# A change to a kernel

A Trainium2 kernel in raw Bass. Each change is traced through the code before it is run; then its result is given, and at the end why.

## The inputs

From the reference program:

~~~python
D_MODEL = 1024
BATCH = 1
SEQ = 512
DEPTH = 1
HEAD_DIM = 64
SCALE = HEAD_DIM ** -0.5
EPS = 1e-6
NEG = -1e30
DIL_PAIRS = ((128, 1), (512, 4), (2048, 16))
N_DIL_GROUPS = len(DIL_PAIRS)
HEADS_A = 8
WIDTH_A = N_DIL_GROUPS * HEADS_A * HEAD_DIM
OUT_A = HEADS_A * HEAD_DIM
ROT_DIM_A = HEAD_DIM // 4
THETA_PARTIAL = 500000.0
HEADS_B_Q = 8
HEADS_B_KV = 2
WIDTH_B_Q = HEADS_B_Q * HEAD_DIM
WIDTH_B_KV = HEADS_B_KV * HEAD_DIM
OUT_B = WIDTH_B_Q
Q_BLOCK = 128
GRID_W = 64
THETA_AXIAL = 10000.0
N_BRANCHES = 2
IN_COLS = 3 * WIDTH_A + WIDTH_B_Q + 2 * WIDTH_B_KV + N_BRANCHES * D_MODEL
N_EXPERTS = 32
TOP_K = 4
D_FF = 1024
SWIGLU_LIMIT = 7.0
SWIGLU_ALPHA = 1.702
EXPERT_BLOCK = 128
DEPTH_2 = 2
CHUNK = 64
NEG_INF = -1e30
N_BRANCH = 3
BR_WIDTH = 512
SGU_BLOCK = 128
SGU_GROUPS = 8
SGU_GROUP_DIM = BR_WIDTH // SGU_GROUPS
MLA_HEADS = 8
MLA_NOPE = 64
MLA_ROPE = 32
MLA_V = 64
MLA_QK = MLA_NOPE + MLA_ROPE
MLA_Q_RANK = 256
MLA_KV_RANK = 128
ROPE_BASE = 10000.0
def setup_inputs(seed=0):
    out = dict(first_inputs(seed))
    for name, value in second_inputs(seed + 1).items():
        if name != "x":
            out[name + "_2"] = value
    return out
def setup_inputs(seed=0):
    import zlib
    import numpy as np
    out = dict(_drawn_inputs(seed))
    spreads = {}
    factors = {'b_gate': 6.055,
     'kn_a': 4.745,
     'qn_b': 3.036,
     'b_gate_up': 3.193,
     'b_down': 3.562,
     'sgu_ln_b_2': 5.314,
     'mla_q_norm_g_2': 5.081,
     'mla_kv_norm_g_2': 3.425}
    for name, (base, spread) in spreads.items():
        noise = np.random.default_rng([zlib.crc32(name.encode()), seed]).standard_normal(out[name].shape)
        drawn = base * np.exp(spread * noise) if base else spread * noise
        out[name] = __import__('jax').numpy.asarray(drawn.astype(out[name].dtype))
    for name, factor in factors.items():
        out[name] = (out[name] * factor).astype(out[name].dtype)
    return out
~~~

## The kernel

This version passes the check below. Parts that the changes do not touch are left out, as marked.

~~~python
from contextlib import ExitStack
import numpy as np
import concourse.bass as bass
from concourse import mybir
P = 128
S = 512
TT = S // P
D = 1024
E = 64
EPS = 1e-6
NEG = -1e30
ATT_SCALE = E ** -0.5
DILATIONS = ((128, 1), (512, 4), (2048, 16))
# ... lines 14 to 20 stand in the diff
BF16 = mybir.dt.bfloat16
I32 = mybir.dt.int32
U32 = mybir.dt.uint32
ALU = mybir.AluOpType
ACT = mybir.ActivationFunctionType
AX = mybir.AxisListType
def rope_tables(dim, theta, pos):
    half = dim // 2
    inv = (theta ** (-(np.arange(half, dtype=np.float32) / np.float32(half)))).astype(np.float32)
    ang = pos.astype(np.float32)[:, None] * inv[None, :]
    c, s = np.cos(ang).astype(np.float32), np.sin(ang).astype(np.float32)
    return np.concatenate([c, c], 1), np.concatenate([-s, s], 1)
def tiled(a):
    return a.reshape(TT, P, -1).transpose(1, 0, 2).reshape(P, -1)
def window_masks():
    t = np.arange(S)
    ok = []
    for window, dil in DILATIONS:
        d = t[None, :] - t[:, None]
        ok.append((d % dil == 0) & (np.abs(d) <= (window // (2 * dil)) * dil))
    cols = []
    for i in range(TT):
        r = slice(i * P, (i + 1) * P)
        lo, hi = near(i)
        cols.append(np.concatenate([ok[2][r], ok[1][r], ok[0][r, lo * P:hi * P]], 1))
    return np.where(np.concatenate(cols, 1), 0.0, NEG).astype(np.float32)
# ... lines 47 to 51 left out
def constant_parts():
    t = np.arange(S)
    r = np.arange(P)
    ca, sa = rope_tables(16, 500000.0, t)
    rc, rs = rope_tables(32, 10000.0, t // GRID_W)
    cc, cs = rope_tables(32, 10000.0, t % GRID_W)
    cm, sm = rope_tables(32, 10000.0, t)
    chunk = np.where((r[None, :] // 64) <= (r[:, None] // 64), 0.0, NEG)
    parts = [
        ("ident", np.eye(P)), ("ropeA_c", tiled(ca)), ("ropeA_s", tiled(sa)),
        ("ropeB_c", tiled(np.concatenate([rc, cc], 1))), ("ropeB_s", tiled(np.concatenate([rs, cs], 1))),
        ("ropeM_c", tiled(cm)), ("ropeM_s", tiled(sm)),
# ... lines 64 to 70 stand in the diff
    return [(n, np.ascontiguousarray(a, dtype=np.float32)) for n, a in parts]
class At(dict):
    def of(self, name):
        return self.get(name, 0)
    def step(self, by, times=1):
        for k, v in by.items():
            self[k] = self.of(k) + times * v
    def inside(self, i, by):
        c = At(self)
        for k, v in by.items():
            c[k] = self.of(k) + i * v
        return c
def build(nc, A, out):
    ctx = ExitStack()
    with ctx:
        consts = constant_parts()
# ... lines 87 to 93 stand in the diff
        CO = {}
        for n, a in consts:
            CO[n] = off
            off += a.shape[1]
        NCONST = off - CON
        GAINS = off
        off += 512
        MASKA = off
        MW = sum(width_a(i) for i in range(TT))
# ... lines 103 to 107 left out
        QST = PTS + 1536
        SM = QST + 1536
        GROW = SM + 1024
        KST = GROW
        BIG = GROW + 1536
        LB = BIG + 6144
        VST = [SM + 256, SM + 512]
        VST3 = [SM + 256, BIG + 25600]
        assert VST3[1] + 768 <= 53200, (BIG, LB)
        def v(o, n, p=P, p0=0):
            return AR[p0:p0 + p, o:o + n]
        def v2(o, a, b, p=P, p0=0):
            return AR[p0:p0 + p, o:o + a * b].rearrange("p (a b) -> p a b", a=a)
        def v3(o, a, b, c, p=P, p0=0):
            return AR[p0:p0 + p, o:o + a * b * c].rearrange("p (a b c) -> p a b c", a=a, b=b)
        def dyn(o, n, p=P, p0=0):
            return AR[p0:p0 + p, bass.ds(o, n)]
        ident = v(CO["ident"], P)
        x3 = v2(X, TT, D)
        hT = v2(HT, 8, S)
        Wh = [v2(W, 4, 512), v2(W + 2048, 4, 512)]
        names = ("const_in mask_in grow_in norm_sq norm_ms norm_sd norm_h tr tr_free "
# ... lines 130 to 145 stand in the diff
        def apart(eng, count):
            if not isinstance(count, int):
                eng.sem_inc(SEM["seen"])
        V, AC, G, PE = nc.vector, nc.scalar, nc.gpsimd, nc.tensor
        ENG = {"pe": PE, "act": AC, "dve": V, "pool": G}
        def fence(who, eng, c):
            ENG[who].drain().then_inc(SEM[who + "_done"], 1)
            for other in ("pe", "act", "dve", "pool"):
                if other != who:
# ... lines 155 to 210 left out
        def dense_sp(sp, c, k, src):
            T = c.of("T") + k
            for h in range(2):
                for dst, s_ in [src(h)]:
# ... lines 215 to 220 left out
                    sp.dma_start(dst, s_).then_inc(SEM["w0_in" if h == 0 else "w1_in"], 16)
        def dense_pe(pe, c, k, lhsT, kt, ncols, before=None, moving=None):
            T = c.of("T") + k
            for h in range(2):
                pe.wait_ge(SEM["w0_in" if h == 0 else "w1_in"], 16 * T + 16)
# ... lines 226 to 251 left out
        def rows(ap2d, kt, h, c0, ncols):
            src = ap2d.rearrange("(k p) n -> p k n", p=P)[:, h * (kt // 2):(h + 1) * (kt // 2), bass.ds(c0, ncols)]
            return Wh[h][:, 0:kt // 2, 0:ncols], src
        def norm_stage(gain, HB, want_h2=False):
            ss = v(SM, 4)
            sd = v(SM + 4, 4)
            hb = v2(HB, TT, D)
            def sp_(sp, c):
                sp_after(sp, c)
                sp.dma_start(v(GROW, D), gain(c).partition_broadcast(P)).then_inc(SEM["grow_in"], 16)
                if want_h2:
                    sp.wait_ge(SEM["norm_h"], up(c.of("norm_h") + 4))
                    apart(sp, c.of("norm_h") + 4)
                    sp.dma_start(H2D.rearrange("(t p) d -> p t d", p=P), hb).then_inc(SEM["h2_out"], 16)
# ... lines 266 to 278 left out
            def dve_(dve, c):
                def mean(tt):
# ... lines 281 to 283 left out
                    V.tensor_scalar(m, m, 1.0 / D, EPS, ALU.mult, ALU.add).then_inc(SEM["norm_ms"], 1)
                dve.wait_ge(SEM["grow_in"], 16 * c.of("grow") + 16)
# ... lines 286 to 306 left out
        def rotate(dst, src, tc, ts, nh, nb, half, paired=False):
# ... lines 308 to 310 left out
            V.tensor_tensor(cu, src, tc.unsqueeze(1).to_broadcast([P, nh, w]), ALU.mult)
            s5 = src.rearrange("p h (b j e) -> p h b j e", b=nb, j=2)
            t4 = ts.rearrange("p (b j e) -> p b j e", b=nb, j=2)
            for b in range(nb):
                for j in range(2):
                    V.tensor_tensor(cv[:, :, b, j], s5[:, :, b, 1 - j],
                                    t4[:, b, j].unsqueeze(1).to_broadcast([P, nh, half]), ALU.mult)
            V.drain()
            cv3 = v(QST + 512, nh * w).rearrange("p (h b) -> p h b", h=nh)
            if paired:
# ... lines 321 to 323 left out
                return V.tensor_tensor(to, by(cu), by(cv3), ALU.add)
            return V.tensor_tensor(dst, cu, cv3, ALU.add)
        def qk_tile(k, cfg, prev):
# ... lines 327 to 334 left out
            def act_(act, c):
                for tt in range(TT):
# ... lines 337 to 348 left out
                    AC.activation(v(SM + 16 + 8 * tt, nh), v(SM + 16 + 8 * tt, nh), ACT.Sqrt).then_inc(SEM["qk_sd"], 1)
            def dve_(dve, c):
                for tt in range(TT):
                    ms = v(SM + 16 + 8 * tt, nh)
# ... lines 353 to 355 left out
                    V.tensor_reduce(ms, SQ[tt][:, 0:nh * E].rearrange("p (h e) -> p h e", h=nh), AX.X, ALU.add)
                    V.drain()
                    V.tensor_scalar(ms, ms, 1.0 / E, EPS, ALU.mult, ALU.add).then_inc(SEM["qk_ms"], 1)
# ... lines 359 to 362 left out
                    V.tensor_tensor(st, st, ms.unsqueeze(2).to_broadcast([P, nh, E]), ALU.mult)
                    V.drain()
                    V.tensor_tensor(st, st, cfg["gain"](c, k).unsqueeze(1).to_broadcast([P, nh, E]), ALU.mult)
# ... lines 366 to 372 left out
        QKT, VA, QBT, KBT, VB, OA, OB = (BIG + o for o in (0, 12288, 18432, 20480, 20992, 21504, 23552))
        w_in = A["w_in"]
        RA = (1, 8, CO["ropeA_c"], CO["ropeA_s"])
        RB = (2, 16, CO["ropeB_c"], CO["ropeB_s"])
# ... lines 377 to 394 left out
        def constants():
            def sp_(sp, c):
                sp.dma_start(x3, A["x"].rearrange("b (t p) d -> p (b t) d", p=P)).then_inc(SEM["const_in"], 16)
                sp.dma_start(v(CON, NCONST), A["consts"]).then_inc(SEM["const_in"], 16)
                sp.dma_start(v(GAINS, 512), A["qk_gains"].partition_broadcast(P)).then_inc(SEM["const_in"], 16)
                sp.dma_start(v(RVAL, 16).bitcast(I32), A["assignment"]).then_inc(SEM["mask_in"], 16)
                sp.dma_start(v(MASKA, MW // 2).bitcast(BF16), A["masks"]).then_inc(SEM["mask_in"], 16)
            def any_(eng, c):
                eng.wait_ge(SEM["const_in"], 48)
            return Stage({}, sp=sp_, pe=any_, act=any_, dve=any_, pool=any_)
        def project_first():
# ... lines 406 to 443 left out
            def v_dve(dve, c):
                dve.wait_ge(SEM["mask_in"], 32)
            return heads, Stage({"T": 3}, sp=v_sp, pe=v_pe, act=v_act, dve=v_dve)
        def attention(a):
            Gn, npairs, wide = a["groups"], a["pairs"], a.get("wide")
            KC = {"u": 8, "g": 8 * Gn, "staged": 2, "bias": 1 if a.get("sp") else 0}
            def prob(x):
                return (SC, SC + 1536, W, W + 2048)[x % 4] if wide else SC + 512 * (x % 4)
# ... lines 452 to 459 left out
            def negmax(x):
                return v(SM + 128 + x % 4, 1)
            def rowsum(x):
                return v(SM + 132 + x % 4, 1)
# ... lines 464 to 472 left out
            def pe_(pe, c0):
# ... lines 474 to 483 left out
                def T(c, x):
                    u, g = c.of("u"), c.of("g")
                    nt = a["W"](x % TT) // P
# ... lines 487 to 495 left out
                def body(c, p, final):
                    u, g = c.of("u"), c.of("g")
                    for x in range(8):
                        _, s, i = place(p, x)
                        nt = a["W"](i) // P
# ... lines 501 to 523 left out
            def act_(act, c0):
                def exp(c, p, x):
                    w = a["W"](x % TT)
# ... lines 527 to 531 left out
                def copy_T(c, x):
                    u, g = c.of("u"), c.of("g")
                    w = a["W"](x % TT)
# ... lines 535 to 554 left out
            def dve_(dve, c0):
                def top(c, p, x):
                    pp, s, i = place(p, x)
                    w = a["W"](i)
# ... lines 559 to 565 left out
                    m = v(SM + 136 + x % 4, 1)
                    sc = PS[:, bank(x):bank(x) + 3].rearrange("p a b -> p (a b)")[:, 0:w]
                    V.tensor_tensor_reduce(out=v(prob(x), w), in0=sc, in1=a["mask"](s, i), scale=1.0,
                                           scalar=-3e38, op0=ALU.add, op1=ALU.max, accum_out=m)
                    V.drain()
                    V.tensor_scalar(negmax(x), m, -a["scale"], None, ALU.mult).then_inc(SEM["sm"], 1)
                def norm(c, p, x):
                    dve.wait_ge(SEM["p_rdy"], up(c.of("u") + x + 1))
                    apart(dve, c.of("u"))
                    r = v(SM + 140 + x % 4, 1)
                    V.reciprocal(r, rowsum(x))
                    V.drain()
                    pr = v(prob(x), a["W"](x % TT))
# ... lines 579 to 627 left out
        def bring_tiles(dst, at, stride):
            src = dyn(at, TT * stride).rearrange("p (k n) -> p k n", k=TT)[:, :, 0:E]
# ... lines 630 to 634 left out
        def attention_first():
# ... lines 636 to 656 left out
            dilated = attention({"groups": 3, "wide": True, "pairs": 4, "scale": ATT_SCALE, "W": width_a,
# ... lines 658 to 660 left out
            grouped = attention({"groups": 1, "pairs": 4, "scale": ATT_SCALE, "W": lambda i: S,
# ... lines 662 to 666 left out
                                 "mask": lambda s, i: v(CO["zeros"], S)})
# ... lines 668 to 693 left out
        def merge_stage(B, nbr, yT, w_branch, w_gate, gate_bias, gb_at):
# ... lines 695 to 699 left out
            def sp_(sp, c0):
                sp_after(sp, c0)
                sp.dma_start(v(gb_at, nbr * D), gate_bias(c0).partition_broadcast(P)).then_inc(SEM["gb_in"], 16)
# ... lines 703 to 728 left out
            def dve_(dve, c0):
                V.memset(v(base, 4096), 0.0)
                V.drain()
                dve.wait_ge(SEM["gb_in"], 16 * c0.of("gb") + 16)
                apart(dve, 16 * c0.of("gb") + 16)
                with dve.Fori(0, 2) as n:
                    c = c0.inside(n, KC)
                    for b in range(nbr):
                        def logits(tt):
                            dve.wait_ge(SEM["mm"], up(unit(c, 2 * b + 1, tt)))
                            apart(dve, unit(c, 2 * b + 1, tt))
                            V.tensor_tensor(v(GS + 512 * tt, 512), PS[:, tt], dyn(gb_at + b * D + n * 512, 512),
                                            ALU.add).then_inc(SEM["ev"], 1)
                            V.drain().then_inc(SEM["sig_in"], 1)
                        def apply(tt):
# ... lines 744 to 751 left out
                            V.tensor_tensor(m, m, g, ALU.add).then_inc(SEM["applied"], 1)
# ... lines 753 to 769 left out
        def out_stage(mT, w_out):
            sp_, pe_ = out_products(mT, w_out)
            def dve_(dve, c0):
                with dve.Fori(0, 2) as n:
                    c = c0.inside(n, {"T": 1})
                    for tt in range(TT):
                        dve.wait_ge(SEM["mm"], up(unit(c, 0, tt)))
                        apart(dve, unit(c, 0, tt))
                        xs = dyn(X + tt * D + n * 512, 512)
                        V.tensor_tensor(xs, xs, PS[:, tt], ALU.add).then_inc(SEM["ev"], 1)
            return Stage({"T": 2}, sp=sp_, pe=pe_, dve=dve_)
        R = SC
# ... lines 782 to 788 stand in the diff
            oh = v2(R + 256, 16, NE)
            M = v2(R + 768, TT, NE)
            tmp = v2(R + 896, 16, NE)
            posd = v2(R + 1408, TT, NE)
            Gm = v2(R + 1536, TT, NE)
            addrf = v(R + 1664, 16)
# ... lines 795 to 801 stand in the diff
                sp.dma_start(sent, A["nobody"]).then_inc(SEM["slot_in"], 16)
                sp.dma_start(v(BT, 512), A["b_gate_up_T"]).then_inc(SEM["slot_in"], 16)
                sp.wait_ge(SEM["slot_in"], 64)
                sp.dma_start(LIST.rearrange("(p n) o -> p (n o)", p=P), sent).then_inc(SEM["list_in"], 16)
            def pe_(pe, c):
                pe.wait_ge(SEM["slot_in"], 64)
                for tt in range(TT):
                    for k in range(8):
                        last = PE.matmul(PS[:, 0, tt * NE:(tt + 1) * NE], hT[:, k, tt * P:(tt + 1) * P],
                                         v2(WR, 8, NE)[:, k], start=(k == 0), stop=(k == 7))
                last.then_inc(SEM["logit_mm"], 1)
                pe.wait_ge(SEM["sel_rdy"], up(1))
                for tt in range(TT):
                    for q in range(tt + 1):
                        PE.matmul(PS[:, 1, tt * NE:(tt + 1) * NE], v(CO["ones"] if q < tt else CO["before"], P),
                                  M[:, q], start=(q == 0), stop=(q == tt))
                for q in range(TT):
                    last = PE.matmul(PS[:, 2, 0:NE], v(CO["ones"], P), M[:, q], start=(q == 0), stop=(q == TT - 1))
                last.then_inc(SEM["pos_mm"], 1)
                pe.wait_ge(SEM["gmat_rdy"], up(1))
                for tt in range(TT):
                    last = PE.transpose(PS[0:NE, 3, tt * P:(tt + 1) * P], Gm[:, tt], ident)
                last.then_inc(SEM["logit_mm"], 1)
            def act_(act, c):
                act.wait_ge(SEM["top_rdy"], up(1))
                AC.activation(e4, e4, ACT.Exp).then_inc(SEM["top_exp"], 1)
                act.wait_ge(SEM["logit_mm"], up(2))
                AC.activation(v(GT, S, NE), PS[0:NE, 3], ACT.Copy)
            def dve_(dve, c):
                dve.wait_ge(SEM["slot_in"], 64)
                dve.wait_ge(SEM["logit_mm"], up(1))
                V.tensor_tensor(lg, PS[:, 0, 0:TT * NE].rearrange("p (t e) -> p t e", t=TT),
                                brow.unsqueeze(1).to_broadcast([P, TT, NE]), ALU.add)
# ... lines 835 to 840 left out
                V.tensor_tensor(e4, mx[:, :, 0:4], mx[:, :, 0:1].to_broadcast([P, TT, 4]), ALU.subtract)
                V.drain().then_inc(SEM["top_rdy"], 1)
                V.tensor_copy(idxf, ix[:, :, 0:4].bitcast(U32))
                V.drain()
                V.tensor_tensor(oh, v(CO["iota_e"], NE).unsqueeze(1).to_broadcast([P, 16, NE]),
                                v(R + 208, 16).unsqueeze(2).to_broadcast([P, 16, NE]), ALU.is_equal)
                V.drain()
                oh4 = v3(R + 256, TT, 4, NE)
                V.tensor_reduce(M, oh4.rearrange("p t k e -> p t e k"), AX.X, ALU.add)
                V.drain().then_inc(SEM["sel_rdy"], 1)
                dve.wait_ge(SEM["top_exp"], up(1))
                V.tensor_reduce(v(R + 1792, 4), e4, AX.X, ALU.add)
                V.drain()
                V.reciprocal(v(R + 1792, 4), v(R + 1792, 4))
                V.drain()
                V.tensor_tensor(gates, e4, v(R + 1792, 4).unsqueeze(2).to_broadcast([P, TT, 4]), ALU.mult)
                V.drain()
                V.tensor_tensor(tmp, oh, v(GATES, 16).unsqueeze(2).to_broadcast([P, 16, NE]), ALU.mult)
                V.drain()
# ... lines 860 to 867 stand in the diff
                                    posd[:, tt].unsqueeze(1).to_broadcast([P, 4, NE]), ALU.mult)
                V.drain()
                V.tensor_reduce(addrf, tmp, AX.X, ALU.add)
                V.drain()
                V.tensor_copy(addr, addrf)
                V.drain().then_inc(SEM["addr_rdy"], 1)
                J = MAXBLK + 1
                cnt, nb, cum = v(TAB, NE, 1), v(TAB + 32, NE, 1), v(TAB + 64, NE, 1)
                t1 = v(TAB + 96, 4 * NE, 1).rearrange("p (e b) -> p e b", e=NE)
                V.tensor_copy(cnt, PS[0:1, 2, 0:NE])
                V.drain()
                V.tensor_tensor(t1, cnt.unsqueeze(2).to_broadcast([1, NE, 4]),
                                v(CO["steps"], 4, 1).unsqueeze(1).to_broadcast([1, NE, 4]), ALU.is_gt)
                V.drain()
                V.tensor_reduce(nb, t1, AX.X, ALU.add)
                V.drain()
                V.tensor_tensor_scan(cum, v(CO["ones"], NE, 1), nb, 0.0, ALU.mult, ALU.add)
                V.drain()
                cmp_ = AR[0:1, HT:HT + J * NE].rearrange("p (j e) -> p j e", j=J)
                cm2 = AR[0:1, HT + 2048:HT + 2048 + J * NE].rearrange("p (j e) -> p j e", j=J)
                V.tensor_tensor(cmp_, cum.unsqueeze(1).to_broadcast([1, J, NE]),
                                v(CO["iota_j"], J, 1).unsqueeze(2).to_broadcast([1, J, NE]), ALU.is_le)
                V.drain()
                V.tensor_tensor(cm2, cmp_, nb.unsqueeze(1).to_broadcast([1, J, NE]), ALU.mult)
                bef, stf, of = v(TAB + 256, J, 1), v(TAB + 320, J, 1), v(TAB + 384, J, 1)
                V.tensor_reduce(bef, cmp_, AX.X, ALU.add)
                V.drain()
                V.tensor_reduce(stf, cm2, AX.X, ALU.add)
                V.drain()
                V.tensor_tensor(stf, v(CO["iota_j"], J, 1), stf, ALU.subtract)
                step, left = v(TAB + 448, NE, 1), v(TAB + 512, J, 1)
                V.memset(step[:, NE - 1:NE], 0.0)
                V.tensor_tensor(step[:, 0:NE - 1], cnt[:, 1:NE], cnt[:, 0:NE - 1], ALU.subtract)
                V.drain()
                V.tensor_tensor(cm2, cmp_, step.unsqueeze(1).to_broadcast([1, J, NE]), ALU.mult)
                V.drain()
                V.tensor_reduce(left, cm2, AX.X, ALU.add)
                V.drain()
                V.tensor_scalar(left, left, cnt[:, 0:1], None, ALU.add)
                V.drain()
                V.scalar_tensor_tensor(left, stf, -float(P), left, ALU.mult, ALU.add)
                V.drain()
# ... lines 910 to 922 stand in the diff
                pool.wait_ge(SEM["addr_rdy"], up(1))
                pool.wait_ge(SEM["list_in"], 16)
                for a_ in range(16):
                    G.indirect_dma_start(out=LIST, out_offset=bass.IndirectOffsetOnAxis(ap=addr.bitcast(U32)[:, a_:a_ + 1], axis=0),
                                         in_=v(RVAL, 16).bitcast(I32)[:, a_:a_ + 1], in_offset=None).then_inc(SEM["listed"], 16)
                pool.wait_ge(SEM["listed"], 16 * 16)
# ... lines 929 to 941 stand in the diff
                return eng.value_load(v(NBLK, 1, 1).bitcast(I32), min_val=1, max_val=MAXBLK)
# ... lines 943 to 954 stand in the diff
                    dn = A["w_down"][bass.ds(e, 1)].rearrange("o (f p) d -> p (o f) d", p=P)
                    srcs = [gu[:, :, 0:512], gu[:, :, 1024:1536], gu[:, :, 512:1024], gu[:, :, 1536:2048],
                            dn[:, 0:4], dn[:, 4:8]]
                    for q in range(6):
                        sp.wait_ge(SEM["ch_free"], up(6 * j + q + 1))
                        apart(sp, 6 * j + q + 1)
                        sp.dma_start(ch[q], srcs[q]).then_inc(SEM[f"ch{q}"], 16)
            def pe_(pe, c):
                pe.wait_ge(SEM["table_rdy"], up(1))
                nb = nblocks(pe)
                for _ in range(6):
                    PE.nop().then_inc(SEM["ch_free"], 1)
                def gather_T(n, free=0):
                    pe.wait_ge(SEM["gathered"], 16 * n)
                    apart(pe, 16 * n)
                    for q in range(8):
                        last = PE.transpose(PS[:, 4 + q // 4, (q % 4) * P:(q % 4 + 1) * P], xg[:, q * P:(q + 1) * P], ident)
                        if q == 0 and free:
                            last.then_inc(SEM["ch_free"], free)
                    last.then_inc(SEM["xt"], 1)
                gather_T(1)
                with pe.Fori(0, nb) as j:
                    pe.wait_ge(SEM["xt_free"], up(j + 1))
                    apart(pe, j + 1)
                    few = entry(pe, FEW, j, 1)
# ... lines 980 to 988 left out
                    def turn_products(h):
                        pe.wait_ge(SEM["gu_out"], up(2 * j + h + 1))
# ... lines 991 to 996 left out
                        last.then_inc(SEM["gu_rdy"], 1)
                    def down(place):
                        pe.wait_ge(SEM["y_rdy"], up(j))
                        apart(pe, j)
                        for f in range(8):
                            if f % 4 == 0:
                                arrived(4 + f // 4)
                                pe.wait_ge(SEM["act_rdy"], up(2 * j + 1 + f // 4))
# ... lines 1005 to 1009 left out
                            if f % 4 == 3:
                                last.then_inc(SEM["ch_free"], 1)
                    with pe.If(few > 0):
                        arrived(0)
                        arrived(1)
                        products(0, range(8)).then_inc(SEM["ch_free"], 2)
# ... lines 1016 to 1019 left out
                        products(1, range(4, 8)).then_inc(SEM["ch_free"], 2)
# ... lines 1021 to 1023 left out
                    with pe.Else():
                        for q in range(4):
                            arrived(q)
                            for f in range(4):
                                for k in range(8):
                                    last = PE.matmul(PS[:, q, f * P:(f + 1) * P], ch[q][:, k, f * P:(f + 1) * P],
                                                     xT[:, k], start=(k == 0), stop=(k == 7))
                                    if q == 2 and f == 0 and k == 0:
                                        last.then_inc(SEM["ch_free"], 1)
                            last.then_inc(SEM["gu_rdy" if q % 2 else "ch_free"], 1)
                        gather_T(j + 2, free=1)
                        down(lambda n: (PS[:, 6 + n], P))
            def act_(act, c):
                act.wait_ge(SEM["table_rdy"], up(1))
                nb = nblocks(act)
                def copy_T(n):
                    act.wait_ge(SEM["xt"], up(n))
                    apart(act, n)
# ... lines 1042 to 1051 stand in the diff
                        apart(act, 2 * j + h + 1)
                        AC.activation(v(SG_, 512), v(GS_, 512), ACT.Sigmoid, scale=ALPHA).then_inc(SEM["sig_g"], 1)
                    def rows_ready():
                        act.wait_ge(SEM["ch_free"], up(6 * j + 12))
                        apart(act, 6 * j + 12)
                        act.wait_ge(SEM["rows_out"], up(j))
                        apart(act, j)
                    with act.If(few > 0):
                        for h in range(2):
                            act.wait_ge(SEM["ch_free"], up(6 * j + 8 + 2 * h))
                            apart(act, 6 * j + 8 + 2 * h)
                            AC.activation(v(GU_ + 512 * h, 512), PS[:, 4 + h], ACT.Copy).then_inc(SEM["gu_out"], 1)
                            gate(h)
                        copy_T(j + 2)
                        rows_ready()
                        AC.activation(v(Y_, 512, HB), PS[0:HB, 6], ACT.Copy)
                        AC.activation(v(Y_ + 512, 512, HB), PS[HB:P, 7], ACT.Copy).then_inc(SEM["y_rdy"], 1)
                    with act.Else():
                        act.sem_inc(SEM["gu_out"], 2)
                        gate(0)
                        gate(1)
                        copy_T(j + 2)
                        rows_ready()
# ... lines 1075 to 1094 stand in the diff
                            return v(BCUR + o + 4 * h, 4).unsqueeze(2).to_broadcast([P, 4, P])
                        dve.wait_ge(SEM["gu_rdy"], up(2 * j + h + 1))
                        apart(dve, 2 * j + h + 1)
                        V.tensor_tensor(g, PS[:, 2 * h].rearrange("p (f t) -> p f t", f=4), bias(0), ALU.add)
                        V.drain()
                        V.tensor_scalar(g, g, LIMIT, None, ALU.min).then_inc(SEM["act_g"], 1)
                        V.tensor_tensor(u, PS[:, 2 * h + 1].rearrange("p (f t) -> p f t", f=4), bias(8), ALU.add)
                        V.drain()
                        V.tensor_scalar(u, u, LIMIT, -LIMIT, ALU.min, ALU.max)
                        V.drain()
                        V.scalar_tensor_tensor(v(US_, 512), v(US_, 512), 1.0, v(GS_, 512), ALU.add, ALU.mult)
                        V.drain()
                        dve.wait_ge(SEM["sig_g"], up(2 * j + h + 1))
# ... lines 1108 to 1113 stand in the diff
                G.drain()
                pool.wait_ge(SEM["table_rdy"], up(1))
                pool.wait_ge(SEM["h2_out"], 16)
                nb = nblocks(pool)
                def gather(n):
                    pool.wait_ge(SEM["tok_rdy"], up(n))
                    apart(pool, n)
                    G.indirect_dma_start(out=xg, out_offset=None, in_=H2D,
                                         in_offset=bass.IndirectOffsetOnAxis(ap=tok.bitcast(U32), axis=0),
                                         bounds_check=S - 1, oob_is_err=False).then_inc(SEM["gathered"], 16)
                gather(1)
                with pool.Fori(0, nb) as j:
                    pool.wait_ge(SEM["xt"], up(j + 1))
# ... lines 1127 to 1132 stand in the diff
                                         bounds_check=S * TOPK - 1, oob_is_err=False).then_inc(SEM["scattered"], 16)
                    pool.wait_ge(SEM["scattered"], 16 * j + 16)
                    apart(pool, 16 * j + 16)
                    pool.sem_inc(SEM["rows_out"])
                pool.wait_ge(SEM["gathered"], nb * 16 + 16)
                apart(pool, nb * 16 + 16)
            return Stage({}, sp=sp_, pe=pe_, act=act_, dve=dve_, pool=pool_)
        def combine_stage():
            BD = W
            def sp_(sp, c):
                sp_after(sp, c)
                sp.dma_start(v(BD, D, NE), A["b_down"]).then_inc(SEM["bdown_in"], 16)
                for tt in range(TT):
                    sp.dma_start(v(BIG + 4096 * tt, 4096),
                                 YD[tt * 512:(tt + 1) * 512, :].rearrange("(p k) d -> p (k d)", k=4)).then_inc(
                                     SEM[f"comb{tt}"], 16)
            def pe_(pe, c):
                pe.wait_ge(SEM["bdown_in"], 16)
# ... lines 1151 to 1155 left out
            def dve_(dve, c):
                dve.wait_ge(SEM["fin_mm"], up(1))
                for tt in range(TT):
                    V.tensor_tensor(x3[:, tt], x3[:, tt], PS[:, 2 * tt:2 * tt + 2].rearrange("p a b -> p (a b)"), ALU.add)
                V.drain()
                for tt in range(TT):
                    dve.wait_ge(SEM[f"comb{tt}"], 16)
                    for k in range(4):
                        V.scalar_tensor_tensor(x3[:, tt], v(BIG + 4096 * tt + D * k, D), v(GATES + 4 * tt + k, 1),
                                               x3[:, tt], ALU.mult, ALU.add)
                        V.drain()
            return Stage({}, sp=sp_, pe=pe_, dve=dve_)
        def output_stage():
            def sp_(sp, c):
                sp_after(sp, c)
                sp.dma_start(out.rearrange("b (t p) d -> p (b t) d", p=P), x3).then_inc(SEM["x_out"], 16)
                sp.wait_ge(SEM["x_out"], 16)
            return Stage({}, sp=sp_)
        YA, YB, YC = BIG, BIG + 2048, BIG + 4096
        def wl(name):
            return lambda c: A[name][bass.ds(c.of("layer"), 1)].rearrange("o a b -> (o a) b")
# ... lines 1177 to 1186 left out
        def sgu_stage():
            U, Vv, Z, WS, SCR, ROW = (LB + o for o in (0, 2048, 4096, 6144, 7168, 9216))
            sp0, pe0 = dense_hT(0, [(0, 512), (512, 512), (1024, 512)])
            st = v(SM, 16)
            def sp_(sp, c):
                sp_after(sp, c)
                l = c.of("layer")
                sp.dma_start(v2(WS, 8, P), A["sgu_w_T"][bass.ds(l, 1)].rearrange("o s g t -> s (o g) t")).then_inc(SEM["ws_in"], 16)
                sp.dma_start(v(ROW, 1024), A["sgu_ln"][bass.ds(l, 1)].rearrange("o w -> (o w)").partition_broadcast(P)).then_inc(SEM["ws_in"], 16)
                sp.dma_start(v(SM + 32, 8), A["sgu_b_T"][bass.ds(l, 1)].rearrange("o t g -> t (o g)")).then_inc(SEM["ws_in"], 16)
# ... lines 1197 to 1227 left out
            def dve_(dve, c):
                layer = c.of("layer")
                v3d = v2(Vv, TT, 512)
                dve.wait_ge(SEM["ws_in"], 48 * layer + 48)
                apart(dve, 48 * layer + 48)
                V.tensor_tensor(v2(WS, 8, P), v2(WS, 8, P), v(CO["tril_T"], P).unsqueeze(1).to_broadcast([P, 8, P]),
# ... lines 1234 to 1238 left out
                for tt in range(TT):
                    last = V.tensor_scalar(v3d[:, tt], v3d[:, tt], st[:, tt:tt + 1], None, ALU.add)
# ... lines 1241 to 1243 left out
                V.tensor_scalar(st[:, 4:8], st[:, 4:8], 1.0 / 512, EPS, ALU.mult, ALU.add).then_inc(SEM["sgu_in"], 1)
# ... lines 1245 to 1251 left out
                V.tensor_tensor(v3d, v3d, v(ROW + 512, 512).unsqueeze(1).to_broadcast([P, TT, 512]), ALU.add)
# ... lines 1253 to 1260 left out
                for q in range(4):
                    V.tensor_tensor(v(SCR + 512 * q, 512).rearrange("p (g x) -> p g x", g=2),
                                    PS[:, 4 + q].rearrange("p (g x) -> p g x", g=2),
                                    v(SM + 32 + 2 * q, 2).unsqueeze(2).to_broadcast([P, 2, 256]), ALU.add)
# ... lines 1265 to 1270 left out
        def latent_stages():
            sp0, pe0 = dense_hT(0, [(1536, 416), (1952, 512)], across=(1,))
            st = v(SM, 8)
            dn = v2(DN, TT, 416)
            def sp_(sp, c):
                sp_after(sp, c)
                sp.dma_start(v(LROW, 384), A["mla_norms"][bass.ds(c.of("layer"), 1)].rearrange("o w -> (o w)").partition_broadcast(P)).then_inc(
                    SEM["bdown_in"], 16)
# ... lines 1279 to 1301 left out
            def dve_(dve, c):
# ... lines 1303 to 1305 left out
                V.tensor_scalar(st[:, 0:4], st[:, 0:4], 1.0 / 256, EPS, ALU.mult, ALU.add)
                V.tensor_scalar(st[:, 4:8], st[:, 4:8], 1.0 / 128, EPS, ALU.mult, ALU.add)
# ... lines 1308 to 1312 left out
                dve.wait_ge(SEM["bdown_in"], 16 * layer + 32)
# ... lines 1314 to 1319 left out
                for tt in range(TT):
                    src = dn[:, tt, 384:416].unsqueeze(1)
                    rotate(v(SM + 64 + 32 * tt, 32).unsqueeze(1), src, v(CO["ropeM_c"] + 32 * tt, 32),
                           v(CO["ropeM_s"] + 32 * tt, 32), 1, 1, 16)
                    V.drain()
                    V.tensor_copy(v3(KV, TT, 8, 160)[:, tt, :, 0:32],
                                  v(SM + 64 + 32 * tt, 32).unsqueeze(1).to_broadcast([P, 8, 32]))
# ... lines 1327 to 1362 left out
            def dve2(dve, c):
                dve.wait_ge(SEM["ev"], up(unit(c, 1, 3)))
                apart(dve, unit(c, 1, 3))
                for tt in range(TT):
                    q = v3(QM, TT, 8, 96)[:, tt, :, 0:32]
                    rotate(q, q, v(CO["ropeM_c"] + 32 * tt, 32), v(CO["ropeM_s"] + 32 * tt, 32), 8, 1, 16)
# ... lines 1369 to 1394 left out
            return latents, raised, turned, attention({"groups": 1, "pairs": 4, "scale": MLA_SCALE, "W": W_,
# ... lines 1396 to 1400 left out
                       "mask": lambda s, i: v(CO["chunk_mask"] + S - W_(i), W_(i))})
        CQK, CV = LB, LB + 4096
        def chunk_stages():
# ... lines 1404 to 1430 left out
            def stage_(pool, c, p, s):
# ... lines 1432 to 1435 left out
                G.tensor_scalar(v(b, 256), raw(s)[:, 0:1].to_broadcast([P, 256]), 1.0 / ATT_SCALE, None, ALU.mult)
# ... lines 1437 to 1441 left out
            def spb(sp, c, p, s):
                src = A["rel_rows"][bass.ds(c.of("layer") * 8 + 2 * p + s, 1)].rearrange("o p w -> (o p) w")
# ... lines 1444 to 1447 left out
            return heads, attention({"groups": 1, "pairs": 4, "scale": ATT_SCALE, "W": W_, "stage": stage_, "sp": spb,
# ... lines 1449 to 1453 left out
        def out_post_stage(mT, w_out, YO):
            products_sp, pe_ = out_products(mT, w_out)
            st = v(SM, 4)
            sq = v(SM + 8, 8)
            yo = v2(YO, TT, D)
            def sp_(sp, c):
                sp_after(sp, c)
                sp.dma_start(v(GROW, D), A["post_g_2"][bass.ds(c.of("layer"), 1)].rearrange("o w -> (o w)").partition_broadcast(P)).then_inc(
                    SEM["grow_in"], 16)
# ... lines 1463 to 1475 left out
            def dve_(dve, c):
                dve.wait_ge(SEM["grow_in"], 16 * c.of("grow") + 16)
                apart(dve, 16 * c.of("grow") + 16)
                for tt in range(TT):
# ... lines 1480 to 1482 left out
                    V.tensor_tensor(s_, sq[:, tt:tt + 1], sq[:, 4 + tt:5 + tt], ALU.add)
                    V.drain()
                    V.tensor_scalar(s_, s_, 1.0 / D, EPS, ALU.mult, ALU.add).then_inc(SEM["post_ms"], 1)
# ... lines 1486 to 1491 left out
                    V.tensor_tensor(x3[:, tt], x3[:, tt], yo[:, tt], ALU.add)
            return Stage({"T": 2, "grow": 1, "post_ms": 4, "post_sd": 4}, sp=sp_, pe=pe_, act=act_, dve=dve_)
        load = constants()
        norm_mix = norm_stage(lambda c: A["norm_mix_g"], BIG)
        heads_1, values_1 = project_first()
        dilated, grouped = attention_first()
        merge_1, turn_merged_1, mT = merge_stage(
            BIG, 2, [v2(OA, 4, S), v2(OB, 4, S)], lambda c, b: A["w_proj_a"] if b == 0 else A["w_proj_b"],
            (lambda c: w_in, 5376), lambda c: A["b_gate"], BIG + 16384)
        out_1 = out_stage(mT, lambda c: A["w_out"])
        norm_ffn = norm_stage(lambda c: A["norm_ffn_g"], BIG, want_h2=True)
# ... lines 1503 to 1505 left out
        norm_pre = norm_stage(lambda c: A["pre_g_2"][bass.ds(c.of("layer"), 1)].rearrange("o w -> (o w)"), LB)
# ... lines 1507 to 1511 left out
        merge_2, turn_merged_2, mT2 = merge_stage(
            LB, 3, YT, lambda c, b: A["w_branch_2"][bass.ds(c.of("layer"), 1)].rearrange("o n c d -> (o n) c d")[b],
            (w2, 4512), lambda c: A["gate_b_2"][bass.ds(c.of("layer"), 1)].rearrange("o w -> (o w)"), SC)
# ... lines 1515 to 1652 left out
        def _(pool):
            c = At()
            for n in names:
                if n not in FROM_ZERO:
# ... lines 1657 to 1686 left out
def lay_out(inputs):
    f = {k: np.ascontiguousarray(a) for k, a in inputs.items()}
    cat = np.concatenate
# ... lines 1690 to 1695 left out
    m["qk_gains"] = cat([f["qn_a"].reshape(-1), f["kn_a"].reshape(-1), f["qn_b"], f["kn_b"]])
    m["b_gate_up_T"] = f["b_gate_up"].reshape(NE, 16, P).transpose(2, 0, 1).reshape(P, NE * 16)
    m["sgu_w_T"] = f["sgu_w_2"].transpose(0, 3, 1, 2)
    m["sgu_b_T"] = f["sgu_b_2"].transpose(0, 2, 1)
    m["sgu_ln"] = cat([f["sgu_ln_g_2"], f["sgu_ln_b_2"]], 1)
    m["mla_norms"] = cat([f["mla_q_norm_g_2"], f["mla_kv_norm_g_2"]], 1)
    r, cc = np.arange(P)[:, None], np.arange(256)[None, :]
    m["rel_rows"] = f["ca_rel_bias_2"][:, :, np.minimum(r + P - cc, 128) + 128].reshape(16, P, 256)
    m["consts"] = cat([a for _, a in constant_parts()], 1)
# ... lines 1705 to 1711 stand in the diff
    from concourse.bass_utils import run_bass_kernel_spmd
    nc = bacc.Bacc("TRN2", target_bir_lowering=False, num_devices=1)
    m = lay_out(inputs)
    A = {k: nc.dram_tensor(f"in_{k}", a.shape, mybir.dt.from_np(a.dtype), kind="ExternalInput").ap() for k, a in m.items()}
    out = nc.dram_tensor("out_0", (1, S, D), F32, kind="ExternalOutput").ap()
    build(nc, A, out)
    r = run_bass_kernel_spmd(nc, [{f"in_{k}": a for k, a in m.items()}], core_ids=[0])
    return r.results[0]["out_0"]
~~~

## The check

Each version is built for the chip and then run in the instruction-level simulator with its race detector on. The run must end, and the outputs must be finite and agree with the reference within bounds. A version can fail by a data race, a semaphore race, a deadlock, NaN or inf, wrong values, a read of memory that it has not written, or a refusal by the build. The simulator fills memory that was never written with NaN and refuses most reads of bytes that still belong to an earlier tile. The race detector takes semaphore waits and drains, with what follows from them, as order. Queue order serves between TensorE's matmuls and transposes, except in the row-tile case below; on another engine it does not order a compute instruction's write after an earlier compute instruction's read, whatever the distance. It also counts as data races, when nothing orders them, two engines on one PSUM bank and 32-partition quadrant, reads included; two matmuls from different row tiles of one tiling mode into one bank and quadrant; and two Pool instructions in which different Q7 cores both read or both write the same 16 partitions, the cores being counted from each operand's start partition. A wait on an engine's compute instruction covers its earlier compute instructions. Most reads of SBUF or PSUM bytes last written under another tensor's name are refused, padding included.

## Change 1, to the kernel above

~~~diff
--- before.py
+++ after.py
@@ -14,7 +14,6 @@
 GRID_W = 64
 NE, TOPK = 32, 4
 LIMIT, ALPHA = 7.0, 1.702
-NPOS = S + P
 MAXBLK = S * TOPK // P + NE
 MLA_SCALE = 96 ** -0.5
 F32 = mybir.dt.float32
@@ -64,7 +63,7 @@
         ("chunk_mask", np.concatenate([np.zeros((P, S - P)), chunk], 1)), ("zeros", np.zeros((P, S))),
         ("before", (r[:, None] < r[None, :]) * 1.0), ("ones", np.ones((P, P))),
         ("tril_T", (r[:, None] <= r[None, :]) * 1.0),
-        ("iota_e", np.tile(np.arange(NE), (P, 1))), ("iota_list", np.tile(np.arange(NE) * NPOS, (P, 1))),
+        ("iota_e", np.tile(np.arange(NE), (P, 1))),
         ("iota_j", np.tile(np.arange(MAXBLK + 1), (P, 1))),
         ("steps", np.tile(np.arange(TOPK) * P, (P, 1))),
     ]
@@ -87,7 +86,7 @@
         AR = ctx.enter_context(nc.sbuf_tensor("arena", [P, 53200], F32))
         PS = ctx.enter_context(nc.psum_tensor("banks", [P, 8, 512], F32))
         H2D = nc.dram_tensor("h2_rows", [S, D], F32, kind="Internal").ap()
-        LIST = nc.dram_tensor("expert_lists", [(NE + 1) * NPOS, 1], I32, kind="Internal").ap()
+        LIST = nc.dram_tensor("expert_lists", [S * NE, 1], I32, kind="Internal").ap()
         YD = nc.dram_tensor("expert_rows", [S * TOPK, D], F32, kind="Internal").ap()
         X, HT, W, CON = 0, 4096, 8192, 12288
         off = CON
@@ -130,16 +129,16 @@
                  "w0_in w1_in w0_free mm ev qk_ms qk_sd qk_ready "
                  "staged qk sm p_rdy normed v_staged pt_rdy pt_free pv o_done "
                  "gb_in sig_in sig_out applied "
-                 "h2_out logit_mm top_rdy top_exp sel_rdy pos_mm addr_rdy list_in listed gathered gmat_rdy table_rdy "
-                 "slot_in ch0 ch1 ch2 ch3 ch4 ch5 ch_free rows_in xt xt_free gu_rdy gu_out act_g sig_g act_rdy rows_out "
+                 "h2_out logit_mm top_rdy top_exp sel_rdy pos_mm addr_rdy list_in listed lists_in gathered gmat_rdy table_rdy "
+                 "slot_in ch0 ch1 ch2 ch3 ch4 ch5 ch_free xt xt_free gu_rdy gu_out act_g sig_g act_rdy rows_out "
                  "y_rdy rsc_rdy tok_rdy scattered bdown_in comb0 comb1 comb2 comb3 fin_mm x_out "
                  "ws_in ws_rdy sgu_mm sgu_in ln_sd lat_ms lat_sd lat_rdy "
                  "bias_rows0 bias_rows1 seen post_ms post_sd "
                  "pe_done act_done dve_done pool_done").split()
         SEM = {n: ctx.enter_context(nc.semaphore(n)) for n in names}
         BASE = 16
-        FROM_ZERO = set("const_in mask_in grow_in w0_in w1_in h2_out gb_in list_in listed gathered slot_in ch0 ch1 ch2 "
-                        "ch3 ch4 ch5 rows_in scattered bdown_in comb0 comb1 comb2 comb3 x_out ws_in bias_rows0 "
+        FROM_ZERO = set("const_in mask_in grow_in w0_in w1_in h2_out gb_in list_in listed lists_in gathered slot_in ch0 ch1 ch2 "
+                        "ch3 ch4 ch5 scattered bdown_in comb0 comb1 comb2 comb3 x_out ws_in bias_rows0 "
                         "bias_rows1 seen pe_done act_done dve_done pool_done".split())
         def up(count):
             return count + BASE
@@ -782,7 +781,8 @@
         GATES, GT, BT = R + 2560, R + 2624, R + 3200
         WR = BIG + 8192
         TAB = QST
-        BE, BOFF, NBLK, FEW = SM + 64, SM + 128, SM + 192, SM + 256
+        LISTS = TT * NE
+        BE, BCOL, NBLK, FEW = SM + 64, SM + 128, SM + 192, SM + 256
         def router_stage():
             lg, mx, ix, e4, idxf = (v2(R, TT, NE), v2(R + 128, TT, 8), v2(R + 160, TT, 8),
                                     v2(R + 192, TT, 4), v2(R + 208, TT, 4))
@@ -795,7 +795,7 @@
             addr = v(R + 1696, 16).bitcast(I32)
             brow = v(R + 1728, NE)
             gates = v2(GATES, TT, 4)
-            sent = v(BIG + 12288, (NE + 1) * NPOS // P).bitcast(I32)
+            sent = v(BIG + 12288, S * NE // P).bitcast(I32)
             def sp_(sp, c):
                 sp.dma_start(v2(WR, 8, NE), A["w_router"].rearrange("(k p) e -> p k e", p=P)).then_inc(SEM["slot_in"], 16)
                 sp.dma_start(brow, A["b_router"].partition_broadcast(P)).then_inc(SEM["slot_in"], 16)
@@ -860,8 +860,8 @@
                 V.tensor_reduce(Gm, v3(R + 896, TT, 4, NE).rearrange("p t k e -> p t e k"), AX.X, ALU.add)
                 V.drain().then_inc(SEM["gmat_rdy"], 1)
                 dve.wait_ge(SEM["pos_mm"], up(1))
-                V.tensor_tensor(posd, PS[:, 1, 0:TT * NE].rearrange("p (t e) -> p t e", t=TT),
-                                v(CO["iota_list"], NE).unsqueeze(1).to_broadcast([P, TT, NE]), ALU.add)
+                V.scalar_tensor_tensor(posd, PS[:, 1, 0:TT * NE].rearrange("p (t e) -> p t e", t=TT), float(NE),
+                                       v(CO["iota_e"], NE).unsqueeze(1).to_broadcast([P, TT, NE]), ALU.mult, ALU.add)
                 V.drain()
                 for tt in range(TT):
                     V.tensor_tensor(tmp[:, 4 * tt:4 * tt + 4], oh[:, 4 * tt:4 * tt + 4],
@@ -910,13 +910,14 @@
                 V.tensor_scalar(left, left, float(P // 2), None, ALU.is_le)
                 V.drain()
                 V.tensor_copy(v(FEW, J, 1).bitcast(I32), left)
-                V.tensor_scalar(stf, stf, float(P), None, ALU.mult)
-                V.drain()
-                V.scalar_tensor_tensor(of, bef, float(NPOS), stf, ALU.mult, ALU.add)
                 V.tensor_scalar(bef, bef, float(NE - 1), None, ALU.min)
                 V.drain()
+                V.scalar_tensor_tensor(of, stf, float(NE), bef, ALU.mult, ALU.add)
+                V.drain()
+                V.tensor_scalar(of, of, float(LISTS - 1), 0.0, ALU.min, ALU.max)
+                V.drain()
                 V.tensor_copy(v(BE, J, 1).bitcast(I32), bef)
-                V.tensor_copy(v(BOFF, J, 1).bitcast(I32), of)
+                V.tensor_copy(v(BCOL, J, 1).bitcast(I32), of)
                 V.tensor_copy(v(NBLK, 1, 1).bitcast(I32), cum[:, NE - 1:NE])
                 V.drain().then_inc(SEM["table_rdy"], 1)
             def pool_(pool, c):
@@ -929,13 +930,16 @@
             return Stage({}, sp=sp_, pe=pe_, act=act_, dve=dve_, pool=pool_)
         XG, XT, AT_, Y_, GS_, US_, SG_ = HT, HT + 1024, HT + 2048, W, W + 1024, W + 1536, W + 2048
         GU_ = HT + 3072
-        IDXL, RSC, TOK, BCUR = W + 2560, W + 2561, W + 2562, W + 2564
+        RSC, TOK, BCUR, ALLR, ALLT = W + 2561, W + 2562, W + 2564, W + 2592, W + 2592 + TT * NE
         ch = [v2(BIG + 4096 * q, 8, 512) for q in range(4)] + [v2(BIG + 4096 * q, 4, D) for q in (4, 5)]
         def expert_stage():
             xg, y = v(XG, D), v(Y_, D)
             xT = v2(XT, 8, P)
             aT = v2(AT_, 8, P)
-            idxl, rsc, tok = (v(o, 1).bitcast(I32) for o in (IDXL, RSC, TOK))
+            rsc, tok = (v(o, 1).bitcast(I32) for o in (RSC, TOK))
+            lists, tokens_of = (v(o, LISTS).bitcast(I32) for o in (ALLR, ALLT))
+            def column(at, col):
+                return AR[:, bass.ds(col + at, 1)].bitcast(I32)
             J = MAXBLK + 1
             HB = P // 2
             def nblocks(eng):
@@ -943,12 +947,12 @@
             def entry(eng, at, j, hi):
                 return eng.value_load(AR[0:1, bass.ds(j + at, 1)].bitcast(I32), min_val=0, max_val=hi)
             def sp_(sp, c):
-                sp.wait_ge(SEM["table_rdy"], up(1))
                 sp.wait_ge(SEM["listed"], 16 * 16)
                 sp_after(sp, c)
+                sp.dma_start(lists.rearrange("p (b e) -> p b e", e=NE),
+                             LIST.rearrange("(b p e) o -> p b (e o)", p=P, e=NE)).then_inc(SEM["lists_in"], 16)
+                sp.wait_ge(SEM["table_rdy"], up(1))
                 nb = nblocks(sp)
-                o0 = entry(sp, BOFF, 0, NE * NPOS)
-                sp.dma_start(idxl, LIST[bass.ds(o0, P), :]).then_inc(SEM["rows_in"], 16)
                 with sp.Fori(0, nb) as j:
                     e = entry(sp, BE, j, NE - 1)
                     gu = A["w_gate_up"][bass.ds(e, 1)].rearrange("o (k p) f -> p (o k) f", p=P)
@@ -1042,10 +1046,6 @@
                     AC.activation(v(XT, D), PS[:, 4:6].rearrange("p a b -> p (a b)"), ACT.Copy).then_inc(SEM["xt_free"], 1)
                 copy_T(1)
                 with act.Fori(0, nb) as j:
-                    o1 = entry(act, BOFF, j + 1, NE * NPOS)
-                    act.wait_ge(SEM["rsc_rdy"], up(j + 1))
-                    apart(act, j + 1)
-                    act.dma_start(idxl, LIST[bass.ds(o1, P), :]).then_inc(SEM["rows_in"], 16)
                     few = entry(act, FEW, j, 1)
                     def gate(h):
                         act.wait_ge(SEM["act_g"], up(2 * j + h + 1))
@@ -1075,20 +1075,19 @@
                         AC.activation(y, PS[:, 6:8].rearrange("p a b -> p (a b)"), ACT.Copy).then_inc(SEM["y_rdy"], 1)
             def dve_(dve, c):
                 nb = nblocks(dve)
-                dve.wait_ge(SEM["rows_in"], 16)
-                V.tensor_scalar(tok, idxl, 2, None, ALU.logical_shift_right).then_inc(SEM["tok_rdy"], 1)
+                dve.wait_ge(SEM["lists_in"], 16)
+                V.tensor_scalar(tokens_of, lists, 2, None, ALU.logical_shift_right)
+                V.drain()
+                V.tensor_copy(tok, column(ALLT, entry(dve, BCOL, 0, LISTS - 1))).then_inc(SEM["tok_rdy"], 1)
                 with dve.Fori(0, nb) as j:
                     e = entry(dve, BE, j, NE - 1)
-                    dve.wait_ge(SEM["rows_out"], up(j))
-                    apart(dve, j)
-                    V.tensor_copy(rsc, idxl)
+                    here = entry(dve, BCOL, j, LISTS - 1)
+                    after = entry(dve, BCOL, j + 1, LISTS - 1)
                     V.tensor_copy(v(BCUR, 16), dyn(BT + e * 16, 16))
-                    V.drain().then_inc(SEM["rsc_rdy"], 1)
-                    dve.wait_ge(SEM["rows_in"], 16 * j + 32)
-                    apart(dve, 16 * j + 32)
                     dve.wait_ge(SEM["gathered"], 16 * j + 16)
                     apart(dve, 16 * j + 16)
-                    V.tensor_scalar(tok, idxl, 2, None, ALU.logical_shift_right).then_inc(SEM["tok_rdy"], 1)
+                    V.tensor_copy(tok, column(ALLT, after))
+                    V.drain().then_inc(SEM["tok_rdy"], 1)
                     for h in range(2):
                         g, u, s_ = v2(GS_, 4, P), v2(US_, 4, P), v2(SG_, 4, P)
                         def bias(o):
@@ -1108,6 +1107,9 @@
                         apart(dve, 2 * j + h + 1)
                         V.tensor_tensor(v(AT_ + 512 * h, 512), v(US_, 512), v(SG_, 512), ALU.mult)
                         V.drain().then_inc(SEM["act_rdy"], 1)
+                    dve.wait_ge(SEM["rows_out"], up(j))
+                    apart(dve, j)
+                    V.tensor_copy(rsc, column(ALLR, here)).then_inc(SEM["rsc_rdy"], 1)
             def pool_(pool, c):
                 G.memset(xg, 0.0)
                 G.memset(y, 0.0)
@@ -1127,6 +1129,8 @@
                     apart(pool, j + 1)
                     gather(j + 2)
                     pool.wait_ge(SEM["y_rdy"], up(j + 1))
+                    apart(pool, j + 1)
+                    pool.wait_ge(SEM["rsc_rdy"], up(j + 1))
                     apart(pool, j + 1)
                     G.indirect_dma_start(out=YD, out_offset=bass.IndirectOffsetOnAxis(ap=rsc.bitcast(U32), axis=0),
                                          in_=y, in_offset=None,
@@ -1705,7 +1709,7 @@
     m["masks"] = window_masks().astype(mybir.dt.np(BF16))
     t = np.arange(S).reshape(TT, P)
     m["assignment"] = (t.T[:, :, None] * TOPK + np.arange(TOPK)).reshape(P, 16).astype(np.int32)
-    m["nobody"] = np.full((P, (NE + 1) * NPOS // P), 1 << 20, np.int32)
+    m["nobody"] = np.full((P, S * NE // P), 1 << 20, np.int32)
     return {k: np.ascontiguousarray(a) for k, a in m.items()}
 def kernel(**inputs):
     import concourse.bacc as bacc
~~~

### Trace

1. The diff, in order.
 - `NPOS` and `iota_list` go, so the constants shrink by 32 columns.
 - `LIST` becomes `[S * NE, 1]`, 16384 words.
 - `rows_in` is replaced by `lists_in`, which joins `FROM_ZERO`.
 - `BOFF` becomes `BCOL` at SM+128, and `LISTS` is 128.
 - `sent` and `nobody` shrink to 128 columns.
 - `posd` becomes position * 32 + expert, by `scalar_tensor_tensor`.
 - `of` becomes step * 32 + expert, clamped to 0..127.
 - `IDXL` goes; `ALLR` and `ALLT` appear at W+2592 and W+2720.
 - SP loads all lists once, now ahead of its `table_rdy` wait.
 - ACT loses the `rsc_rdy` wait and the per-block index DMA.
 - DVE shifts all lists once, copies `tok` by column, and moves the `rsc` copy to the end of its trip.
 - Pool gains a `rsc_rdy` wait before the scatter.

2. Addresses. A token names an expert once, so a position is at most 511 and the largest address is 511*32+31 = 16383, the last row. Two assignments never share a (position, expert) pair. All values stay far below 2^24, so the fp32 arithmetic is exact. `scalar_tensor_tensor` has one PSUM input, `PS[:, 1, ...]`, and one SBUF input, which the Trainium skill's PSUM page permits (at most one PSUM tensor input).

3. Is the load the inverse of that address? `"(b p e) o -> p b (e o)"` puts word (b*128+p)*32+e at partition p, column b*32+e. Block b of expert e is therefore column 32*b+e, and `of` is `stf * NE + bef`. They agree. `sent` covers 128*128 = 16384 words, so every row holds 1<<20 or an assignment, and no unwritten word is read.

4. Table past the end. `stf` is j less the blocks of finished experts, so it is not negative. At j = nb, `bef` is 32, cut to 31, and `stf` is 0: column 31. Larger j is clamped at 127, inside `max_val` of `LISTS - 1`. The gather for block nb now fetches expert 31's first tokens instead of nothing; no scatter follows it, so it has no result. J is 49, so BE (SM+64 to 112), BCOL (SM+128 to 176), NBLK (192) and FEW (256) do not meet.

5. Drains in the table. The `bef` minimum is drained before `of` reads it, `of` is drained before the clamp, and the clamp before the copies. `stf` is no longer scaled in place, and `left` used it earlier in block units; that use is unchanged.

6. Space in W. Y_ 0..1023, GS_ 1024..1535, US_ 1536..2047, SG_ 2048..2559, RSC 2561, TOK 2562, BCUR 2564..2579, ALLR 2592..2719, ALLT 2720..2847. Nothing overlaps, and the region runs to 4095. These bytes belong to the one tensor `arena`.

7. The moved SP load. Could it read LIST early? `sp.wait_ge(SEM["listed"], 16 * 16)` needs all sixteen indirect DMAs in full, and Pool issued those after `list_in`. The target's older use as weights is covered by the `sp_after` that already preceded the index load in this area; its body is left out. The `table_rdy` wait still stands before `nblocks(sp)` and before every `entry`.

8. DVE before the loop. `dve.wait_ge(SEM["lists_in"], 16)` meets the only increment of that semaphore, at its full value. The shift writes `tokens_of`, a drain follows, then `tok` is copied from a register column. `[P, 1]` at `bass.ds(col + at, 1)` has the same form as `dyn(BT + e * 16, 16)`. An int32 copy of 1<<20 is exact by the VectorE page's 2^24 limit, and 1<<18 stays outside `S - 1`.

9. `tok` by trips. Trip 0: DVE waits `gathered` 16, so gather(1) has finished with `tok`; it writes and `V.drain().then_inc` raises `tok_rdy` to 2 (less base), meeting gather(2). Trip 5: `gathered` 96, then 7 for gather(7). Last trip nb-1: `gathered` 16*nb, then nb+1 for gather(nb+1), whose completion Pool awaits at 16*nb+16. Counts agree. A later gather cannot add to `gathered` before DVE's wait, since it needs the following `tok_rdy`.

10. BCUR lost the drain that raised `rsc_rdy`. Does `bias` read it too soon? The new drain after the `tok` copy comes before the h loop. The next overwrite follows drains after `bias(8)` was read.

11. `rsc` by trips. Trip 0: `rows_out` 0 passes, `rsc` is copied, `rsc_rdy` is 1; Pool waits `y_rdy` 1 and `rsc_rdy` 1, scatters, waits `scattered` 16, raises `rows_out` to 1. Trip 1: DVE waits `rows_out` 1, so scatter 0 is complete before the overwrite. Trip j repeats this with j. Column `here` is block j, matching the y rows that PE and ACT produced from gather j+1 in one-based count.

12. Deadlock? DVE in trip j gives `tok_rdy` and both `act_rdy` before it waits for `rows_out` j. Scatter j-1 needs `y_rdy` j and `rsc_rdy` j, both from earlier trips' work. Pool's gather(j+2) needs `tok_rdy` j+2, given at the start of DVE trip j without `rows_out`. No cycle appears.

13. Semaphore race on `rows_out`? Increment j+1 follows scatter j, which needs `rsc_rdy` j+1, after DVE's wait for j, and `y_rdy` j+1, after ACT's wait in `rows_ready`. Without the new Pool wait the scatter's read of `rsc` would be open against DVE's copy; the line closes it.

14. ACT lost `rsc_rdy` at its top. In the Else branch `act.sem_inc(SEM["gu_out"], 2)` now has no wait in front of it within its trip. Can it meet PE's `gu_out` wait of the trip before? `rows_ready` of trip j-1 waited `ch_free` 6(j-1)+12, raised by PE at the end of `down`, after `turn_products`. So PE's earlier waits have passed. Writing y is guarded by `rows_ready` itself, and `sig_g` and `act_g` still alternate.

15. AT_ and the PSUM banks. DVE no longer waits `rows_out` at its top. Its write of AT_ follows `gu_rdy` of the same trip, which PE raises after the previous `down` in PE order; banks 0 to 3 hang on the same wait. None of this needs the early `rows_out` wait. PE's left-out lines do not change.

16. Constants. `lay_out` concatenates `constant_parts()` and build derives offsets from it, so the 32-column shift is consistent. No printed line still names `rows_in`, `BOFF`, `NPOS` or `idxl`.

17. Weighing. The riskiest access is the late `rsc` overwrite against the scatter reading it; `dve.wait_ge(SEM["rows_out"], up(j))` and Pool's `rsc_rdy` wait close both directions. A remaining doubt lies in the left-out `sp_after` and the builder's treatment of the register columns. The forecast is a pass.

Verdict before the run: it passes the check (chance of passing: 87 in 100).

### Result

The version passed the check. It also gave the right result on a Trainium2 chip.

## Why change 1 passed

A near version failed with a data race:

~~~text
RaceCondition: Single-core race (core 0)
READ(arena) without proper synchronization with prior op WRITE(arena) which is DVE instruction #776, but this READ is only synchronized with DVE instructions through #775.
Prior Instruction I-9281 : DVE TensorCopy out=[dt.float32@arena_set+10756:[[53200, 128], [1, 16]]] in=[dt.float32@arena_set:R[DVE_tmp_9288][[53200, 128], [1, 16]]] 
Current Instruction I-9309 : DVE TensorTensor out=[dt.float32@arena_set+9216:[[53200, 128], [1, 512]]] in=[dt.float32@banks_set:[[4096, 128], [1, 512]], dt.float32@arena_set+10756:[[53200, 128], [1, 4], [0, 128]]] op=AluOpType.add 
~~~

From that version to this one:

~~~diff
--- before.py
+++ after.py
@@ -1087,5 +1087,6 @@
                     dve.wait_ge(SEM["gathered"], 16 * j + 16)
                     apart(dve, 16 * j + 16)
-                    V.tensor_copy(tok, column(ALLT, after)).then_inc(SEM["tok_rdy"], 1)
+                    V.tensor_copy(tok, column(ALLT, after))
+                    V.drain().then_inc(SEM["tok_rdy"], 1)
                     for h in range(2):
                         g, u, s_ = v2(GS_, 4, P), v2(US_, 4, P), v2(SG_, 4, P)
~~~

The change deletes `V.drain().then_inc(SEM["rsc_rdy"], 1)`, the drain that stood right after the copy into BCUR. The easiest place to break is therefore `V.tensor_copy(v(BCUR, 16), dyn(BT + e * 16, 16))`, whose result `bias(0)` and `bias(8)` read on the same engine in the h loop. The new `V.drain().then_inc(SEM["tok_rdy"], 1)` lies between them and orders both copies before any bias read.

The near version put the increment on the `tok` copy and had no drain. Its message names the pair: a 16-wide DVE TensorCopy at arena+10756, which is 8192 + 2564, BCUR, and a TensorTensor into arena+9216, which is GS_, that reads 10756 as its bias. That read was ordered only through #775; the write is #776. The waits in between do not help: `gu_rdy` for block j needs the products of rows gathered earlier, not the `tok_rdy` raised after this copy.

The deciding rule comes from the check: waits and drains give order, DVE queue order does not. The Trainium skill's VectorE page agrees that consecutive DVE instructions do not make a read-after-write safe, though it measured one intervening DVE op as enough. Here the `tok` copy intervenes, so harm from the near version on a chip is not run.

The trace in hindsight. The forecast was right, and step 10 decided it: it asked whether `bias` reads BCUR too soon once the `rsc_rdy` drain is gone, and closed that with the drain the near version lacked. Step 17 ranked the late `rsc` overwrite as riskiest; the near run broke at BCUR instead.

Step 4 is false in "Larger j is clamped at 127": past the end the column is 32 * (j - nb) + 31, so nb+1 to nb+3 give 63, 95 and 127, and the clamp acts only from nb+4 (159). The loop reads no further than j = nb, so nothing follows from it.

Step 7 rested on the left-out `sp_after` body, and step 15 partly on left-out PE lines. The result settles the open doubts about `sp_after` and the register columns for this version.

To carry over. When a change to a VectorE loop removes or moves a drain that carried a semaphore increment, list every earlier write that drain also covered, and check that another drain, or a wait that covers that write, stands between it and each same-engine read.
